# A change to a kernel

A Trainium2 kernel in raw Bass. Each change is traced through the code before it is run; then its result is given, and at the end why.

## The inputs

From the reference program:

~~~python
D_MODEL = 1024
BATCH = 1
SEQ = 256
DEPTH = 1
HEAD_DIM = 64
HEADS_PER_GROUP = 4
ATTN_GROUPS = ((128, 1), (512, 4), (2048, 16))
N_ATTN_HEADS = HEADS_PER_GROUP * len(ATTN_GROUPS)
ATTN_WIDTH = N_ATTN_HEADS * HEAD_DIM
KEYS_PER_QUERY = ATTN_GROUPS[0][0] // ATTN_GROUPS[0][1] + 1
MAX_WINDOW = max(w for w, _ in ATTN_GROUPS)
Q_BLOCK = 128
NEG_INF = -1e30
CONV_CH = 512
CONV_WIDTH = 31
N_BRANCHES = 2
IN_COLS = 2 * CONV_CH + 3 * ATTN_WIDTH + N_BRANCHES * D_MODEL
REL_BUCKETS = 32
REL_MAX_DISTANCE = 2048
PEER_HEADS = 8
PEER_N_KEYS = 128
PEER_N_EXPERTS = PEER_N_KEYS * PEER_N_KEYS
PEER_KEY_DIM = 256
PEER_TOPK = 16
TOKEN_CHUNK = 128
EPS = 1e-6
kernel_name = "hybrid_conv_dilattn_peer_block"
_drawn_inputs = setup_inputs
def setup_inputs(seed: int = 0) -> dict:
    key = jax.random.key(seed)
    ks = jax.random.split(key, 20)
    f32 = jnp.float32
    nrm = lambda k, shape, s: jax.random.normal(k, shape, f32) * s
    L, D = DEPTH, D_MODEL
    return {
        "x": nrm(ks[0], (BATCH, SEQ, D), 1.0),
        "w_in": nrm(ks[1], (L, D, IN_COLS), D ** -0.5),
        "conv_b_glu": nrm(ks[2], (L, 2 * CONV_CH), 0.02),
        "conv_dw_w": nrm(ks[3], (L, CONV_WIDTH, 1, CONV_CH), CONV_WIDTH ** -0.5),
        "conv_dw_b": nrm(ks[4], (L, CONV_CH), 0.02),
        "conv_ln_g": 1.0 + nrm(ks[5], (L, CONV_CH), 0.02),
        "conv_ln_b": nrm(ks[6], (L, CONV_CH), 0.02),
        "conv_w_proj": nrm(ks[7], (L, CONV_CH, D), CONV_CH ** -0.5),
        "conv_b_proj": nrm(ks[8], (L, D), 0.02),
        "q_norm_g": 1.0 + nrm(ks[9], (L, HEAD_DIM), 0.02),
        "k_norm_g": 1.0 + nrm(ks[10], (L, HEAD_DIM), 0.02),
        "rel_bias": nrm(ks[11], (REL_BUCKETS, N_ATTN_HEADS), 0.5),
        "attn_w_proj": nrm(ks[12], (L, ATTN_WIDTH, D), ATTN_WIDTH ** -0.5),
        "mix_w_out": nrm(ks[13], (L, D, D), D ** -0.5),
        "norm1_g": 1.0 + nrm(ks[14], (L, D), 0.02),
        "norm2_g": 1.0 + nrm(ks[15], (L, D), 0.02),
        "peer_w_q": nrm(ks[16], (L, D, PEER_HEADS * PEER_KEY_DIM), D ** -0.5),
        "peer_sub_keys": nrm(ks[17], (L, PEER_HEADS, 2, PEER_N_KEYS, PEER_KEY_DIM // 2), (PEER_KEY_DIM // 2) ** -0.5),
        "peer_u": nrm(ks[18], (L, PEER_N_EXPERTS, D), D ** -0.5),
        "peer_v": nrm(ks[19], (L, PEER_N_EXPERTS, D), 0.5),
    }
def setup_inputs(seed=0):
    import zlib
    import numpy as np
    out = dict(_drawn_inputs(seed))
    spreads = {}
    factors = {'q_norm_g': 5.217, 'k_norm_g': 6.511}
    for name, (base, spread) in spreads.items():
        noise = np.random.default_rng([zlib.crc32(name.encode()), seed]).standard_normal(out[name].shape)
        drawn = base * np.exp(spread * noise) if base else spread * noise
        out[name] = __import__('jax').numpy.asarray(drawn.astype(out[name].dtype))
    for name, factor in factors.items():
        out[name] = (out[name] * factor).astype(out[name].dtype)
    return out
~~~

## The kernel

This version passes the check below. Parts that the changes do not touch are left out, as marked.

~~~python
from contextlib import ExitStack
import numpy as np
import concourse.bass as bass
from concourse import mybir
F32 = mybir.dt.float32
F32R = mybir.dt.float32r
U32 = mybir.dt.uint32
F16 = mybir.dt.float16
ALU = mybir.AluOpType
ACT = mybir.ActivationFunctionType
AX = mybir.AxisListType
P = 128
D = 1024
T = 256
KB = D // P
TC = T // P
CONV_CH, TAPS = 512, 31
CB = CONV_CH // P
HEADS, HD = 12, 64
SLOTS, GROUPS = 4, 3
AW = HEADS * HD
AB = AW // P
WINDOWS = ((128, 1), (512, 4), (2048, 16))
BUCKETS, MAX_DISTANCE = 32, 2048
PH, NK, TOPK = 8, 128, 16
HALVES = 2 * PH
EPS = 1e-6
NEG = -1e30
LOWEST = -3.0e38
BW = 384
T_GLU, T_QK, T_V, T_GATE = 0, 8, 20, 26
T_ATT, T_CONV, T_MIX, T_WQ = 42, 48, 52, 60
N_FRONT = 76
N_U = N_V = NK
RING = 4
LEAD = 3
AHEAD = 2
SHIFT = 8
ACT_SHIFT = 24
CHUNK_STEPS = PH // 2 + 9
TOP_TILES = 48
EXP_TILE = 52
PICK_TILE = 60
HALF = NK // 2
GATE_SCALE = 2.0 ** 15
WARM_UP = 27
G_SHARED = N_FRONT + HALF + LEAD
TOK = 8
PAIR = 2
GROUPS_N = T // TOK
BIAS_AT = {6: (0, 1, 2)}
QSS_AT, KSS_AT, KB_AT = 16, 20, 22
SCORES_AT = {24: (0, 1), 25: (2, 3), 26: (4, 5), 27: (6, 7), 28: (8, 9), 30: (10, 11)}
WEIGHTS_AT = 32
SCALE_AT = {34: (0, 1, 2, 3), 36: (4, 5, 6, 7), 37: (8, 9), 38: (10, 11)}
TURN_AT = {37: (0, 1, 2, 3), 38: (4, 5, 6, 7), 39: (8, 9, 10, 11)}
ATTEND_AT = {38: (0, 1), 39: (2, 3), 40: (4, 5)}
LNSUM_AT, LNVAR_AT = 33, 37
RS2_AT = 2
XG_ACT = 5
NORM_AT = {2: (0, 1), 3: (2, 3), 4: (4, 5), 5: (6, 7)}
TAPS_IN = {8: 1, 9: 2, 10: 2, 11: 2, 12: 1, 13: 2, 14: 2, 15: 2, 16: 1, 17: 2, 18: 2, 19: 2, 20: 1, 21: 1, 22: 2,
           23: 1, 24: 1, 25: 1, 26: 1, 27: 1, 30: 1}
TAPS_AT = {}
for _n, _count in TAPS_IN.items():
    _first = sum(c for n, c in TAPS_IN.items() if n < _n)
    TAPS_AT[_n] = range(_first, _first + _count)
def jobs_in_order():
    order = []
    for n in range(T_ATT):
        if n < T_QK:
            order.append((("glu", n), n))
            if n == 2:
                order.append((("ssq1",), None))
        elif n < T_V:
            order.append((("qk", n - T_QK), n))
        elif n < T_GATE:
            order.append((("v", (n - T_V) // 2) if (n - T_V) % 2 else None, n))
        else:
            order.append((("gate", n - T_GATE), n))
        order += [(("bias", h), None) for h in BIAS_AT.get(n, ())]
        if n == QSS_AT:
            order.append((("qss",), None))
        if n == KSS_AT:
            order.append((("kss",), None))
# ... lines 86 to 108 left out
ORDER = jobs_in_order()
STEP_OF_JOB = {job: i + 1 for i, (job, _) in enumerate(ORDER) if job}
STEP_OF_TILE = {tile: i + 1 for i, (_, tile) in enumerate(ORDER) if tile is not None}
FRONT_STEPS = len(ORDER)
N_SC = 2 * HALVES // 4
JOBS = [job for job, _ in ORDER if job] + [("sc", j) for j in range(N_SC)]
_first_pT, _attn, _mix = [JOBS.index(job) for job in (("pT", 0), ("attn", 0), ("mix", 0))]
BANK_OF = {job: i % 6 if i < _first_pT else i % 7 if i < _attn else (i - _mix + 6) % 8 if i < _mix
           else 4 + (i - _mix + 2) % 4 for i, job in enumerate(JOBS)}
BY_DVE = ("glu", "kb", "score", "lnsum", "o", "conv", "attn", "mix", "wq")
def freed_by_dve(job):
    return job[0] in BY_DVE or (job[0] == "pT" and job[1] % 2 == 1)
FREED = {}
# ... lines 122 to 125 left out
PAIRS = [(0, 2), (1, 3), (4, 6), (5, 7), (8, 10), (9, 11)]
C_N1, C_N2, C_GLU, C_DW, C_DWB = 0, 8, 16, 24, 24 + CB * TAPS
C_LNG = C_DWB + CB
C_LNB = C_LNG + CB
C_BP = C_LNB + CB
C_QG = C_BP + KB
C_KG = C_QG + 1
N_COLS = C_KG + 1
def hybrid_block(nc, x_t, front, cols, rel_bias, onehot, sub_keys, u_tiles, v_tiles, out):
    bias_row = nc.dram_tensor("bias_row", (HEADS, BW), F32, kind="Internal").ap()
    toeplitz = nc.dram_tensor("toeplitz", (HEADS, P * BW), F32, kind="Internal").ap()
    with ExitStack() as ctx:
        def sb(name, shape, dt=F32, stack=ctx):
            return stack.enter_context(nc.sbuf_tensor(name, shape, dt))
        def sem(name):
            return ctx.enter_context(nc.semaphore(name))
        bank = [ctx.enter_context(nc.psum_tensor(f"bank{i}", [P, 512], F32)) for i in range(8)]
# ... lines 143 to 150 left out
        def tmp(name, shape, dt=F32):
            return sb(name, shape, dt, inner)
# ... lines 153 to 196 left out
        def part(t0, n):
            return act[:, t0:t0 + n, :].rearrange("p a t -> p (a t)")
        S = part(112, 16).rearrange("p (u n) -> p u n", n=NK)
# ... lines 200 to 216 left out
        yout = part(0, 8)
        raw_in = [sem(f"raw_in{i}") for i in range(RING)]
        x_in = [sem(f"x_in{i}") for i in range(2)]
        prm_in, rel_in, row_out, bias_out, bias_in, sk_in, y_out = [sem(s) for s in (
            "prm_in", "rel_in", "row_out", "bias_out", "bias_in", "sk_in", "y_out")]
# ... lines 222 to 251 left out
        a_hi, a_lo = sem("a_hi"), sem("a_lo")
        y_began, y_bank = sem("y_began"), sem("y_bank")
        y_dve, y_act = sem("y_dve"), sem("y_act")
        def wait(eng, s, value):
            if not isinstance(value, int) or value > 0:
                eng.wait_ge(s, value)
        def freed(eng, job):
            wait(eng, dve_evac if freed_by_dve(job) else act_evac, FREED[job])
        def job_done(eng, job):
            eng.wait_ge(pe_step, STEP_OF_JOB[job])
        def step_of(base, it, j):
            if isinstance(it, int) and base + 4 * it + j < N_FRONT:
                return STEP_OF_TILE[base + 4 * it + j]
            return it * 4 + (FRONT_STEPS + base + j - N_FRONT + 1)
        def slot_of(base, j):
            return (base + j) % RING
        def uses(base, it, j):
            return it + ((base + j) // RING + 1)
        def wait_raw(eng, base, it, j):
            eng.wait_ge(raw_in[slot_of(base, j)], uses(base, it, j) * 16)
        def split_hi(act_e, base, it, j):
            s = slot_of(base, j)
            wait_raw(act_e, base, it, j)
            if not (isinstance(it, int) and base + 4 * it + j < RING):
                wait(act_e, pe_step, step_of(base - 4, it, j))
            act_e.copy(hi[:, s, :], raw[:, s, :]).then_inc(hi_ready, 1)
        def by_dve(base, j):
            if base + j < 2:
                return True
            if U0 + LEAD <= base + j < G_SHARED:
                return False
            if base == V0 + LEAD:
                return True
            return slot_of(base, j) == 3 or (base + j >= G_SHARED and slot_of(base, j) == 1)
        def wait_lo(eng, base, it, j):
            eng.wait_ge(lo_ready[slot_of(base, j)], uses(base, it, j))
        def split_lo(eng, base, it, j):
            s = slot_of(base, j)
            eng.wait_ge(hi_ready, it * 4 + (base + j + 1))
            eng.tensor_tensor(lo[:, s, :], raw[:, s, :], hi[:, s, :].bitcast(F32), ALU.subtract)\
               .then_inc(lo_ready[s], 1)
        def whole(k, round_):
            return sq[:, k, :] if round_ else bank[6][:, T:2 * T] if k % 2 else bank[7][:, 0:T]
        def copy_pT(eng, copy, h):
            job_done(eng, ("pT", h))
            if h >= 4:
                job_done(eng, ("o", (h - 4) // 2))
            copy(pT[:, h % 4, :, :], bank[BANK_OF[("pT", h)]][:, 0:3 * P].rearrange("p (a n) -> p a n", a=3))\
                .then_inc(dve_evac if freed_by_dve(("pT", h)) else act_evac, 1)
        U0, V0 = N_FRONT, N_FRONT + N_U
        S_U, S_V = FRONT_STEPS, FRONT_STEPS + N_U
        block = ctx.enter_context(nc.Block())
        def store(eng, b):
            c, cols = b // 2, slice(b % 2 * 512, b % 2 * 512 + 512)
            eng.dma_start(out[c][:, cols], yout[:, 512 * b:512 * b + 512]).then_inc(y_out, 16)
        @block.sync
        def _(sp):
            for r in range(2):
                sp.dma_start(resid[:, 4 * r:4 * r + 4, :], x_t[:, 4 * r:4 * r + 4, :]).then_inc(x_in[r], 16)
            def load(src, base, it, j):
                if not (isinstance(it, int) and base + 4 * it + j < RING):
                    wait_lo(sp, base - 4, it, j)
                sp.dma_start(raw[:, slot_of(base, j), :], src).then_inc(raw_in[slot_of(base, j)], 16)
            for g in range(N_FRONT):
                load(front[g], g, 0, 0)
                if g == 2:
                    sp.dma_start(prm[:, KB:N_COLS], cols[:, KB:N_COLS]).then_inc(prm_in, 16)
                if g == 5:
                    sp.dma_start(oneh[:, :, :], onehot).then_inc(rel_in, 16)
                    sp.dma_start(relx[0:BUCKETS, :], rel_bias).then_inc(rel_in, 16)
                if g == 11:
                    freed(sp, ("bias", GROUPS - 1))
                    for i in range(GROUPS):
                        sp.dma_start(bias_row[SLOTS * i:SLOTS * (i + 1), :],
                                     p3[SLOTS * i:SLOTS * (i + 1), i, :]).then_inc(row_out, 16)
                if g == 13:
                    sp.wait_ge(row_out, 16 * GROUPS)
                if 13 <= g < 13 + HEADS // 2:
                    h = slice(2 * (g - 13), 2 * (g - 13) + 2)
                    sp.dma_start(toeplitz[h, :].rearrange("h (p w) -> p h w", w=BW),
                                 bias_row[h, :].unsqueeze(0).broadcast_to([P, 2, BW])).then_inc(bias_out, 16)
                if g == 20:
                    sp.wait_ge(bias_out, 16 * (HEADS // 2))
                if 20 <= g < 20 + HEADS // 2:
                    for h in (2 * (g - 20), 2 * (g - 20) + 1):
                        sp.dma_start(bias[:, h, :], toeplitz[h, P - 1:P - 1 + P * (BW - 1)].rearrange(
                            "(p w) -> p w", w=BW - 1)[:, 0:T]).then_inc(bias_in, 16)
                if g == T_MIX:
                    freed(sp, ("score", 11))
                    sp.dma_start(skT, sub_keys).then_inc(sk_in, 16)
            with sp.Fori(0, N_U // RING) as it:
                for j in range(RING):
                    load(u_tiles[it * RING + j], U0, it, j)
            with sp.Fori(0, N_V // RING) as it:
                for j in range(RING):
                    load(v_tiles[it * RING + j], V0, it, j)
            for b in range(3):
                sp.wait_ge((y_act, y_dve)[b % 2], b // 2 + 1)
                store(sp, b)
            sp.wait_ge(y_out, 16 * 4)
        @block.gpsimd
        def _(pool):
            pool.memset(relx[BUCKETS:BUCKETS + 1, :], NEG).then_inc(const, 1)
            pool.wait_ge(const, 1)
            pool.memset(ones[:, :], 1.0).then_inc(const, 1)
            pool.memset(ident[:, :], 0.0).then_inc(const, 1)
            pool.memset(u_pad[:, :, 0:TAPS - 1], 0.0).then_inc(const, 1)
            pool.memset(kmask[:, :], 0.0).then_inc(const, 1)
            pool.wait_ge(const, 5)
            for r in range(2):
                pool.memset(kmask[r * HD:(r + 1) * HD, HEADS - 2 + r:HEADS - 1 + r], 1.0).then_inc(const, 1)
                pool.wait_ge(const, 6 + r)
            pool.affine_select(out=ident[:, :], in_=ident[:, :], compare_op=ALU.not_equal, fill=1.0,
                               base=0, pattern=[[-1, P]], channel_multiplier=1).then_inc(const, 1)
            pool.iota(iota[:, :], pattern=[[1, TOPK]], base=0, channel_multiplier=0,
                      allow_small_or_imprecise_dtypes=True).then_inc(const, 1)
            def lo_of(g):
                if not by_dve(g, 0):
                    split_lo(pool, g, 0, 0)
            for g in range(N_FRONT + LEAD):
                lo_of(g)
            pool.wait_ge(y_began, 1)
            pool.wait_ge(normed, 2 * KB)
            pool.iota(iota_nk[:, :, :], pattern=[[1, NK], [0, PAIR]], base=0, channel_multiplier=0,
                      allow_small_or_imprecise_dtypes=True).then_inc(const, 1)
            for base, tiles in ((U0 + LEAD, HALF), (G_SHARED, HALF), (V0 + HALF + LEAD, N_V - RING - HALF)):
                with pool.Fori(0, tiles // RING) as it:
                    for j in range(RING):
                        if not by_dve(base, j):
                            split_lo(pool, base, it, j)
        @block.scalar
        def _(a):
            def split_norm(k, round_):
                a.wait_ge(normed, KB * round_ + k + 1)
                a.copy(nrm_hi[:, k, :], whole(k, round_)).then_inc(nhi, 1)
            def bias_rows(h):
                job_done(a, ("bias", h))
                a.copy(p3[0:HEADS, h, :], bank[BANK_OF[("bias", h)]][0:HEADS, 0:BW]).then_inc(act_evac, 1)
            a.dma_start(prm[:, C_N1:C_N1 + KB], cols[:, C_N1:C_N1 + KB]).then_inc(gain_in, 16)
            a.preload_act_table(ACT.Sqrt)
            a.wait_ge(gain_in, 16)
# ... lines 393 to 413 left out
            def exp_of(s):
                c, pair = divmod(s, len(PAIRS))
                w = P * (c + 1)
                a.wait_ge(score_max, s + 1)
                for h in PAIRS[pair]:
                    pr = p3[:, h, c * P:c * P + w]
                    col = c * HEADS + h
                    a.activation(pr, pr, ACT.Exp, bias=negm[:, col:col + 1],
                                 accum_out=lsum[:, col:col + 1]).then_inc(exps, 1)
            def evac_front(n):
# ... lines 424 to 429 left out
                elif n < T_V:
# ... lines 431 to 438 left out
                    a.activation(sq[:, i % KB, :], b, ACT.Square).then_inc(qk_sq, 1)
                    a.copy(qk[:, i, :], b).then_inc(act_evac, 1)
                elif n >= T_GATE:
                    i = n - T_GATE
                    job_done(a, ("gate", i))
                    a.copy(gsig[:, i, :], bank[BANK_OF[("gate", i)]][:, 0:T]).then_inc(act_evac, 1)
                if T_V <= n < T_GATE and (n - T_V) % 2:
                    i = (n - T_V) // 2
# ... lines 447 to 459 left out
            def copy_o(b):
                job_done(a, ("o", b))
                a.copy(o_hi[:, b, :], bank[BANK_OF[("o", b)]][:, 0:T]).then_inc(o_hi_ready, 1)
            for n in range(T_ATT):
                if n > 3:
# ... lines 465 to 472 left out
                if n == KSS_AT + 1:
                    a.wait_ge(rk_ready, 2)
                    a.copy(rk_parts[:, 0, :], rk).then_inc(rk_high, 1)
                evac_front(n)
                for i in SCORES_AT.get(n - 2, ()):
# ... lines 478 to 502 left out
            def gate_sigmoid(i):
                freed(a, ("gate", 2 * KB - 1))
                a.activation(gsig[:, 4 * i:4 * i + 4, :], gsig[:, 4 * i:4 * i + 4, :], ACT.Sigmoid)\
                 .then_inc(gates_ready, 1)
            for n in range(T_ATT, T_CONV):
# ... lines 508 to 512 left out
                if n == T_ATT + 2:
                    a.wait_ge(silu, CB)
                    a.copy(cu_hi[:, :, :], acc[:, :, :]).then_inc(cu_h, 1)
                if n in (T_ATT + 3, T_ATT + 4):
                    gate_sigmoid(n - T_ATT - 3)
# ... lines 518 to 520 left out
            for b in range(KB):
                if b % 2 == 0:
                    split_hi(a, T_CONV + b // 2 + LEAD, 0, 0)
                a.wait_ge(merged, b + 1)
                a.copy(nrm_hi[:, b, :], bank[BANK_OF[("conv", b)]][:, 0:T]).then_inc(m_hi, 1)
            split_hi(a, T_MIX + LEAD, 0, 0)
            for b in range(KB):
# ... lines 528 to 541 left out
            for j in range(N_SC):
                a.wait_ge(sc_ready, j + 1)
                a.copy(S[:, 4 * j:4 * j + 4, :], bank[BANK_OF[("sc", j)]][:, :].rearrange(
                    "p (u n) -> p u n", n=NK)).then_inc(act_evac, 1)
            def gelu(base_i, it, j):
                a.wait_ge(pe_step, it * 4 + (S_U + base_i + j + 1))
                a.activation(act[:, it * 4 + (base_i + j), :], bank[4 + j % 2][:, 0:T], ACT.Gelu).then_inc(gelu_done, 1)
# ... lines 549 to 561 left out
            def a_split(base_i, it, j):
                wait(a, pe_step, it * 4 + (S_V + base_i + j - 3))
                a.copy(act_hi[:, (base_i + j) % RING, :], act[:, it * 4 + (base_i + j), :]).then_inc(a_hi, 1)
            def key_round(it, last=False):
                for j in range(RING):
                    split_hi(a, U0 + HALF + LEAD, it, j)
                    if last and j == RING - 1:
                        a.wait_ge(gated, GROUPS_N)
                        a.wait_ge(blocks_free, 1)
                        for first_act in range(AHEAD):
                            a_split(first_act, 0, 0)
                    gelu(HALF, it, j)
# ... lines 574 to 577 left out
            for half in range(2):
                with a.Fori(0, HALF // RING - 1) as it:
                    for j in range(RING):
                        a_split(HALF * half + AHEAD, it, j)
                        split_hi(a, V0 + HALF * half + LEAD, it, j)
                for j in range(RING):
                    if half == 0 and j == RING - AHEAD:
                        a.wait_ge(gated, GROUPS_N * 2)
                    if half == 0 or j < RING - AHEAD:
                        a_split(HALF * (half + 1) - RING + AHEAD, 0, j)
                    if half == 0 or j == 0:
                        split_hi(a, V0 + HALF * (half + 1) - RING + LEAD, 0, j)
            for i, b in enumerate((0, 2, 3)):
                a.wait_ge(y_bank, b + 1)
                a.copy(yout[:, 512 * b:512 * b + 512], bank[b][:, :]).then_inc(y_act, 1)
            a.wait_ge(y_act, 3)
            store(a, 3)
        @block.vector
        def _(dve):
            links = [0]
            def link(ins):
                links[0] += 1
                ins.then_inc(chain, 1)
                dve.wait_ge(chain, links[0])
            def lo_of(g):
                if by_dve(g, 0):
                    split_lo(dve, g, 0, 0)
            def normalise(gain, round_, ks):
                def lower(k):
                    dve.wait_ge(nhi, KB * round_ + k + 1)
                    dve.tensor_tensor(nrm_lo[:, k, :], whole(k, round_), nrm_hi[:, k, :].bitcast(F32), ALU.subtract)\
                       .then_inc(nlo, 1)
# ... lines 610 to 620 left out
            def x_lo(k):
                dve.wait_ge(xhi, k + 1)
                i, gain = k % KB, (C_N1, C_N2)[k // KB] + k % KB
                dve.scalar_tensor_tensor(out=xg_lo[:, i, :], in0=resid[:, i, :], scalar=prm[:, gain:gain + 1],
                                         in1=xg_hi[:, i, :].bitcast(F32), op0=ALU.mult, op1=ALU.subtract)\
                   .then_inc(xlo, 1)
# ... lines 627 to 630 left out
                x_lo(k)
            for k in range(XG_ACT, KB):
                dve.tensor_scalar(xg_hi[:, k, :], resid[:, k, :], prm[:, C_N1 + k:C_N1 + k + 1], None, ALU.mult)\
                   .then_inc(xhi, 1)
                x_lo(k)
            lo_of(0)
            lo_of(1)
            for i in range(2):
                part_ = bank[6 + i][:, :].rearrange("p (k t) -> p k t", t=T)
                dve.wait_ge(squared, 2 + i)
                dve.tensor_tensor(part_ if i else sq[:, 0:2, :], sq[:, 2 * i:2 * i + 2, :], part_, ALU.add)\
                   .then_inc(pair_sums, 1)
            lo_of(3)
            dve.wait_ge(pair_sums, 2)
            dve.tensor_tensor(sq[:, 0:2, :], sq[:, 0:2, :], part_, ALU.add).then_inc(pair_sums, 1)
            dve.wait_ge(prm_in, 16)
            dve.tensor_tensor(gains[:, :], prm[:, C_QG:C_QG + 1], prm[:, C_KG:C_KG + 1], ALU.mult).then_inc(gains_ready, 1)
            freed(dve, ("ssq1",))
            dve.reciprocal(rs[:, 0, 0:T], rs[:, 0, 0:T]).then_inc(rs_ready, 1)
            dve.wait_ge(rs_ready, 1)
            dve.tensor_copy(bank[6][:, 0:T], rs[:, 0, 0:T]).then_inc(rs_ready, 1)
            def times_rs(n, to):
                job_done(dve, ("glu", n))
                dve.tensor_tensor(to, bank[BANK_OF[("glu", n)]][:, 0:T], rs[:, 0, 0:T], ALU.mult).then_inc(dve_evac, 1)
            def glu(b):
                value = bank[BANK_OF[("glu", 2 * b + 1)]][:, 0:T]
                job_done(dve, ("glu", 2 * b + 1))
                dve.tensor_tensor(value, value, rs[:, 0, 0:T], ALU.mult).then_inc(value_scaled, 1)
                dve.wait_ge(value_scaled, b + 1)
                dve.wait_ge(sig_ready, b + 1)
                dve.scalar_tensor_tensor(out=u_pad[:, b, TAPS - 1:], in0=value, scalar=prm[:, C_GLU + b:C_GLU + b + 1],
                                         in1=sig[:, b, :], op0=ALU.add, op1=ALU.mult).then_inc(dve_evac, 1)
            def conv_tap(w):
                for b in range(CB):
# ... lines 665 to 667 left out
                    if w == 0:
                        dve.wait_ge(const, 4)
                        freed(dve, ("glu", 2 * b + 1))
                        dve.tensor_scalar(part_sum, src, wt, prm[:, C_DWB + b:C_DWB + b + 1], ALU.mult, ALU.add)\
                           .then_inc(tap, 1)
# ... lines 673 to 676 left out
            def k_norm(i):
                two = qk[:, AB + 2 * i:AB + 2 * i + 2, :].rearrange("p a t -> p (a t)")
                job_done(dve, ("kb", i))
                if i == 0:
                    dve.wait_ge(gains_ready, 1)
                dve.scalar_tensor_tensor(out=two, in0=two, scalar=gains[:, 0:1], in1=bank[BANK_OF[("kb", i)]][:, :],
                                         op0=ALU.mult, op1=ALU.mult).then_inc(dve_evac, 1)
            def score(s):
# ... lines 685 to 687 left out
                job_done(dve, ("score", s))
                for r, h in enumerate(PAIRS[pair]):
                    col = c * HEADS + h
                    ins = dve.scalar_tensor_tensor(out=p3[:, h, c * P:c * P + w],
# ... lines 692 to 699 left out
            def group_weights():
                dve.wait_ge(lns, 1)
                link(dve.tensor_tensor(lse[:, :], lnl[:, :], negm[:, :], ALU.subtract))
                lse4 = lse[:, :].rearrange("p (c g s) -> p c s g", c=TC, g=GROUPS)
                for c in range(TC):
                    link(dve.tensor_reduce(gmax[:, c * SLOTS:(c + 1) * SLOTS], lse4[:, c], AX.X, ALU.max))
                for c in range(TC):
                    l3 = lse[:, c * HEADS:(c + 1) * HEADS].rearrange("p (g s) -> p g s", g=GROUPS)
                    m3 = gmax[:, c * SLOTS:(c + 1) * SLOTS].unsqueeze(1).broadcast_to([P, GROUPS, SLOTS])
                    dve.tensor_tensor(l3, l3, m3, ALU.subtract).then_inc(wexp, 1)
            def group_factors():
                dve.wait_ge(lns, 2)
                ew4 = ew[:, :].rearrange("p (c g s) -> p c s g", c=TC, g=GROUPS)
                for c in range(TC):
                    link(dve.tensor_reduce(gsum[:, c * SLOTS:(c + 1) * SLOTS], ew4[:, c], AX.X, ALU.add))
                for c in range(TC):
                    z3 = zz[:, c * HEADS:(c + 1) * HEADS].rearrange("p (g s) -> p g s", g=GROUPS)
                    l3 = lsum[:, c * HEADS:(c + 1) * HEADS].rearrange("p (g s) -> p g s", g=GROUPS)
                    g3 = gsum[:, c * SLOTS:(c + 1) * SLOTS].unsqueeze(1).broadcast_to([P, GROUPS, SLOTS])
                    link(dve.tensor_tensor(z3, l3, g3, ALU.mult))
                link(dve.reciprocal(fac[:, :], zz[:, :]))
                link(dve.tensor_tensor(fac[:, :], fac[:, :], ew[:, :], ALU.mult))
            def scale_probs(h):
                for c in range(TC):
                    pr = p3[:, h, c * P:(c + 1) * P + c * P]
                    col = c * HEADS + h
                    dve.scalar_tensor_tensor(out=pr, in0=pr, scalar=fac[:, col:col + 1], in1=bank[7][:, 0:P * (c + 1)],
                                             op0=ALU.mult, op1=ALU.mult).then_inc(scaled, 1)
            def low_o(b):
                dve.wait_ge(o_hi_ready, b + 1)
                dve.tensor_tensor(o_lo[:, b, :], bank[BANK_OF[("o", b)]][:, 0:T], o_hi[:, b, :].bitcast(F32),
                                  ALU.subtract).then_inc(dve_evac, 1)
            def attention_after(n):
                for b in ATTEND_AT.get(n, ()):
                    low_o(b)
                for h in TURN_AT.get(n, ()):
                    if freed_by_dve(("pT", h)):
                        copy_pT(dve, dve.tensor_copy, h)
# ... lines 738 to 809 left out
            def low_merged(b):
                dve.wait_ge(m_hi, b + 1)
                dve.tensor_tensor(nrm_lo[:, b, :], bank[BANK_OF[("conv", b)]][:, 0:T], nrm_hi[:, b, :].bitcast(F32),
                                  ALU.subtract).then_inc(dve_evac, 1)
# ... lines 814 to 840 left out
            def times_rs2(u):
                job_done(dve, ("wq", u))
                dve.tensor_tensor(qT[:, u, :], bank[BANK_OF[("wq", u)]][:, 0:T], rs[:, 0, 0:T], ALU.mult)\
                   .then_inc(dve_evac, 1)
# ... lines 845 to 873 left out
            def candidates(c):
                t3 = topv[:, c * HALVES:(c + 1) * HALVES, :]
                link(dve.tensor_tensor(cand[:, :, :].rearrange("p h (a b) -> p h a b", a=TOPK),
                                       t3[:, 0::2, :].unsqueeze(3).broadcast_to([P, PH, TOPK, TOPK]),
                                       t3[:, 1::2, :].unsqueeze(2).broadcast_to([P, PH, TOPK, TOPK]), ALU.add))
# ... lines 879 to 926 left out
            def softmax_gates():
                dve.wait_ge(gexp, 1)
                e3 = ex[:, :].rearrange("p (u k) -> p u k", k=TOPK)
                link(dve.tensor_reduce(zs[:, 0, :], e3, AX.X, ALU.add))
                link(dve.reciprocal(zs[:, 1, :], zs[:, 0, :]))
                dve.tensor_tensor(gate[:, :, :].rearrange("p c (u k) -> p (c u) k", k=TOPK), e3,
                                  zs[:, 1, :].unsqueeze(2).broadcast_to([P, TC * PH, TOPK]), ALU.mult)\
                   .then_inc(gate_ready, 1)
# ... lines 935 to 956 left out
                def at(x, m):
                    return x.rearrange("p (a b) -> p a b", b=PAIR).unsqueeze(2).broadcast_to([P, TOK // PAIR, m, PAIR])
                def every_pair(x, m):
                    return x.unsqueeze(1).broadcast_to([P, TOK // PAIR, m, PAIR])
# ... lines 961 to 971 left out
            def multiply(half, it, g):
                n = it * 2 + (half * GROUPS_N + g)
                wait(dve, gate_mm, n + 1)
                av = act[:, half * HALF:(half + 1) * HALF, bass.ds(it * (2 * TOK) + g * TOK, TOK)]
                gv = bank[6 + g][:, 0:TOK * HALF].rearrange("p (q n) -> p n q", q=TOK)
                dve.scalar_tensor_tensor(out=av, in0=gv, scalar=1.0 / GATE_SCALE, in1=av, op0=ALU.mult, op1=ALU.mult)\
                   .then_inc(gated, 1)
            def low_part(base_i, it, j):
                dve.wait_ge(a_hi, it * 4 + (base_i + j + 1))
                s = (base_i + j) % RING
                dve.tensor_tensor(act_lo[:, s, :], act[:, it * 4 + (base_i + j), :], act_hi[:, s, :].bitcast(F32),
                                  ALU.subtract).then_inc(a_lo, 1)
            def gate_body(half, it, first=False, last=False):
                base = U0 + HALF if half == 0 else V0
                for j in range(RING):
                    if j == 0 and first:
                        dve.wait_ge(gelu_done, HALF * (half + 1))
                    if half == 1 and not (last and j >= RING - AHEAD):
                        low_part(AHEAD, it, j)
                    if first and j % 2 == 0:
                        multiply(half, it, j // 2)
                    elif j == 0:
                        multiply(half, it, 0)
                        multiply(half, it, 1)
                    if first and j in (1, 2):
                        one_hots(half, it, 1 + j)
                    elif not first and j in (1, 2) and not last:
                        one_hots(half, it, 1 + j)
                    elif j in (1, 2) and last and half == 0:
# ... lines 1001 to 1006 left out
            for half in range(2):
                if half == 0:
                    one_hots(0, 0, 0)
                    one_hots(0, 0, 1)
                gate_body(half, 0, first=True)
                with dve.Fori(1, HALF // RING - 1) as it:
                    gate_body(half, it)
                gate_body(half, HALF // RING - 1, last=True)
            for first_act in range(AHEAD):
                low_part(HALF + first_act, 0, 0)
            with dve.Fori(0, HALF // RING - 1) as it:
                for j in range(RING):
                    low_part(HALF + AHEAD, it, j)
                    if by_dve(V0 + HALF + LEAD, j):
                        split_lo(dve, V0 + HALF + LEAD, it, j)
            for j in range(RING - AHEAD):
                low_part(N_V - RING + AHEAD, 0, j)
                if j == 0:
                    split_lo(dve, V0 + N_V - 1, 0, 0)
            dve.wait_ge(y_bank, 2)
            dve.tensor_copy(yout[:, 512:D], bank[1][:, :]).then_inc(y_dve, 1)
        @block.tensor
        def _(pe):
            done = [0]
            def step(ins):
                done[0] += 1
                ins.then_inc(pe_step, 1)
            def start(job):
                before = [other for other in JOBS[:JOBS.index(job)] if BANK_OF[other] == BANK_OF[job]]
                if before:
                    freed(pe, before[-1])
                return bank[BANK_OF[job]]
            def product(dst, s, units, vec_hi, vec_lo, base, it, j, first=True, last=True):
                wait_lo(pe, base, it, j)
                n = len(units)
                for i, (u, k) in enumerate(units):
                    for p_, (w_, x_) in enumerate(((hi, vec_hi), (hi, vec_lo), (lo, vec_hi))):
                        ins = pe.matmul(dst, w_[:, s, u * P:(u + 1) * P], x_[:, k, :],
                                        start=first and i == 0 and p_ == 0, stop=last and i == n - 1 and p_ == 2)
                return ins
            def full(n, job, vec_hi=nrm_hi, vec_lo=nrm_lo):
                b = start(job)
                return product(b[:, 0:T], n % RING, [(k, k) for k in range(KB)], vec_hi, vec_lo, n, 0, 0)
            def bias_row(h):
                b = start(("bias", h))
                step(pe.matmul(b[0:HEADS, 0:BW], relx[:, :], oneh[:, h, :], start=True, stop=True))
# ... lines 1053 to 1055 left out
            pe.wait_ge(const, 7)
            def high_products(b, n):
                pe.wait_ge(hi_ready, n + 1)
                for k in range(KB):
                    pe.wait_ge(xlo, k + 1)
                    for x_ in (xg_hi, xg_lo):
                        pe.matmul(b[:, 0:T], hi[:, n, k * P:(k + 1) * P], x_[:, k, :],
                                  start=k == 0 and x_ is xg_hi, stop=False)
            def low_products(b, n):
                wait_lo(pe, n, 0, 0)
                for k in range(KB):
                    ins = pe.matmul(b[:, 0:T], lo[:, n, k * P:(k + 1) * P], xg_hi[:, k, :],
                                    start=False, stop=k == KB - 1)
                step(ins)
            def first_tiles():
                b0, b1, b2 = [start(("glu", n)) for n in range(3)]
                high_products(b0, 0)
                high_products(b1, 1)
                low_products(b0, 0)
                low_products(b1, 1)
                high_products(b2, 2)
                low_products(b2, 2)
                b = start(("ssq1",))
                pe.wait_ge(pair_sums, 3)
                for k in range(2):
                    ins = pe.matmul(b[:, 0:T], ones[:, :], sq[:, k, :], start=k == 0, stop=k == 1)
                step(ins)
            def two_tiles(jobs, tiles, parts_ready, vec_hi, vec_lo):
                banks = [start(job) for job in jobs]
                for k in range(KB):
                    parts_ready(k)
                    for b, n in zip(banks, tiles):
                        ins = product(b[:, 0:T], n % RING, [(k, k)], vec_hi, vec_lo, n, 0, 0,
                                      first=k == 0, last=k == KB - 1)
                        if k == KB - 1:
                            step(ins)
            def q_sums(c):
                b = start(("qss",)) if c == 0 else bank[BANK_OF[("qss",)]]
                if c == 0:
                    pe.wait_ge(qk_sq, AB)
                for i in range(AB):
                    col = c * HEADS + 2 * i
                    ins = pe.matmul(b[:, col:col + 2], sq[:, i, c * P:(c + 1) * P], kmask[:, HEADS - 2:HEADS],
                                    start=c == 0 and i == 0, stop=True, skip_group_check=True)
                if c == TC - 1:
                    step(ins)
            def k_sums():
                b = start(("kss",))
                pe.wait_ge(qk_sq, 2 * AB)
                for i in range(AB):
                    ins = pe.matmul(b[0:HEADS, 0:T], kmask[:, HEADS - 2 - 2 * i:2 * HEADS - 2 - 2 * i],
                                    sq[:, (AB + i) % KB, :], start=i == 0, stop=i == AB - 1)
                step(ins)
            def spread_k(i):
                b = start(("kb", i))
                pe.wait_ge(rk_ready, 3)
                for r in range(2):
                    for p_ in range(2):
                        ins = pe.matmul(b[:, r * T:(r + 1) * T], ksel[:, 2 * i + r, :], rk_parts[:, p_, :],
                                        start=r == 0 and p_ == 0, stop=p_ == 1, skip_group_check=True)
                step(ins)
# ... lines 1117 to 1129 left out
            def scores(two):
# ... lines 1131 to 1134 left out
                for r in range(2):
                    for b, s in zip(banks, two):
                        h = PAIRS[s % len(PAIRS)][r]
                        rows = slice((h % 2) * HD, (h % 2 + 1) * HD)
                        ins = pe.matmul(b[:, r * w:(r + 1) * w], qk[rows, h // 2, c * P:(c + 1) * P],
                                        qk[rows, AB + h // 2, 0:w], start=r == 0, stop=True, skip_group_check=True)
                        if r:
                            step(ins)
            def turn(h):
                b = start(("pT", h))
                pe.wait_ge(scaled, 2 * h + 2)
                pe.wait_ge(const, 8)
                for r in range(3):
                    ins = pe.transpose(b[:, r * P:(r + 1) * P], p3[:, h, r * P:(r + 1) * P], ident[:, :])
                step(ins)
            def attend(bl):
                b = start(("o", bl))
                for r in range(2):
                    freed(pe, ("pT", 2 * bl + r))
                for part_, (c, cols, first, last) in enumerate(((0, slice(0, P), True, True), (0, slice(P, T), True, False),
                                                                (1, slice(P, T), False, True))):
                    for r in range(2):
                        h = 2 * bl + r
                        ins = pe.matmul(b[r * HD:(r + 1) * HD, cols], v[:, c, h * HD:(h + 1) * HD], pT[:, h % 4, part_, :],
                                        start=first, stop=last, skip_group_check=True)
                step(ins)
# ... lines 1161 to 1254 left out
            def u_tile(base_i, it, j, last=False):
                wait(pe, gelu_done, it * 4 + (base_i + j - 1))
                b, units = bank[4 + j % 2][:, 0:T], [(k, k) for k in range(KB)]
                if last:
                    product(b, j, units[:RING], nrm_hi, nrm_lo, U0 + base_i, it, j, last=False).then_inc(blocks_free, 1)
                    ins = product(b, j, units[RING:], nrm_hi, nrm_lo, U0 + base_i, it, j, first=False)
                else:
                    ins = product(b, j, units, nrm_hi, nrm_lo, U0 + base_i, it, j)
                ins.then_inc(pe_step, 1)
            def gates(half, it, g):
                n = it * 2 + (half * GROUPS_N + g)
                pe.wait_ge(spread, n * 2 + 2)
                for q in range(TOK):
                    for i in range(2):
                        ins = pe.matmul(bank[6 + g][:, q * HALF:(q + 1) * HALF], ohA[:, g, q // PAIR, :, q % PAIR],
                                        ohB[:, g, q // PAIR, i, :, q % PAIR], start=i == 0, stop=i == 1, skip_group_check=True)
                ins.then_inc(gate_mm, 1)
# ... lines 1272 to 1290 left out
            def groups_ahead(it, j):
                first = isinstance(it, int) and it == 0
                return ((0, 1) if j == 0 else ()) if not first else ((j // 2,) if j % 2 == 0 else ())
            def u_and_gates(it, last=False):
                for j in range(RING):
                    for g in groups_ahead(it, j):
                        gates(0, it, g)
                    u_tile(HALF, it, j, last and j == RING - 1)
# ... lines 1299 to 1302 left out
            def v_tile(base_i, it, j):
                wait_lo(pe, V0 + base_i, it, j)
                pe.wait_ge(a_hi, it * 4 + (base_i + j + 1))
                for a_, products in ((act_hi, (hi, lo)), (act_lo, (hi,))):
                    if a_ is act_lo:
                        pe.wait_ge(a_lo, it * 4 + (base_i + j + 1))
                    for c in range(TC):
                        for v_ in products:
                            for half in range(2):
                                ins = pe.matmul(bank[2 * c + half][:, :], a_[:, j, c * P:(c + 1) * P],
                                                v_[:, j, half * 512:(half + 1) * 512],
                                                start=False, stop=False, skip_group_check=True)
                ins.then_inc(pe_step, 1)
            def v_and_gates(it):
                for j in range(RING):
                    for g in groups_ahead(it, j):
                        gates(1, it, g)
                    v_tile(0, it, j)
            v_and_gates(0)
            with pe.Fori(1, HALF // RING) as it:
                v_and_gates(it)
            with pe.Fori(0, HALF // RING - 1) as it:
                for j in range(RING):
                    v_tile(HALF, it, j)
            for j in range(RING - 2):
                v_tile(N_V - RING, 0, j)
            for b in range(4):
                c, cols = b // 2, slice(b % 2 * 512, b % 2 * 512 + 512)
                for j in (RING - 2, RING - 1):
                    wait_lo(pe, V0 + N_V - RING, 0, j)
                    pe.wait_ge(a_hi, N_V - RING + j + 1)
                    pe.wait_ge(a_lo, N_V - RING + j + 1)
                    for a_, v_ in ((act_hi, hi), (act_hi, lo), (act_lo, hi)):
                        ins = pe.matmul(bank[b][:, :], a_[:, j, c * P:(c + 1) * P], v_[:, j, cols],
                                        start=False, stop=j == RING - 1 and a_ is act_lo, skip_group_check=True)
                ins.then_inc(y_bank, 1)
def bucket_rows():
    n = 255 - np.arange(BW)
    exact = BUCKETS // 2
    nf = np.maximum(n, 1).astype(np.float32)
    large = exact + (np.log(nf / np.float32(exact)) / np.float32(np.log(MAX_DISTANCE / exact))
                     * np.float32(BUCKETS - exact)).astype(np.int32)
    bucket = np.where(n < exact, n, np.minimum(large, BUCKETS - 1))
    rows = np.zeros((BUCKETS + 1, GROUPS, BW), np.float32)
    for g, (window, dilation) in enumerate(WINDOWS):
        valid = (n >= 0) & (n <= window) & (n % dilation == 0)
        rows[np.where(valid, bucket, BUCKETS), g, np.arange(BW)] = 1.0
    return rows
def kernel(**inputs):
# ... lines 1352 to 1354 left out
    def tiles(w, blocks):
        k = w.shape[0] // P
        return w.reshape(k, P, -1, P).transpose(2, 0, 1, 3)[blocks].reshape(-1, 8, P, P)\
                .transpose(0, 2, 1, 3).reshape(-1, P, 8 * P)
    glu = [b for pair in zip(range(CB, 2 * CB), range(CB)) for b in pair]
    n_in = a["w_in"].shape[2] // P
    n_v = 2 * CB + 2 * AB
    w_v = a["w_in"][0][:, n_v * P:(n_v + AB) * P].reshape(KB, P, AB // 2, 2, P).transpose(2, 0, 3, 1, 4)\
        .reshape(-1, 8, P, P).transpose(0, 2, 1, 3).reshape(-1, P, 8 * P)
    front = np.concatenate([
        tiles(a["w_in"][0], glu + list(range(2 * CB, n_v))),
        w_v,
        tiles(a["w_in"][0], list(range(n_v + AB, n_in))),
# ... lines 1368 to 1372 left out
    def col(x):
        return x.reshape(-1, P).T
    cols = np.concatenate([
# ... lines 1376 to 1378 left out
        np.tile(a["q_norm_g"][0], 2)[:, None], np.tile(a["k_norm_g"][0], 2)[:, None],
    ], axis=1)
    arrays = {
        "x_t": a["x"][0].T.reshape(KB, P, T).transpose(1, 0, 2),
        "front": front,
        "cols": cols,
        "rel_bias": a["rel_bias"],
        "onehot": bucket_rows(),
# ... lines 1387 to 1392 left out
    args = [nc.dram_tensor(k, x.shape, mybir.dt.from_np(x.dtype), kind="ExternalInput").ap()
            for k, x in arrays.items()]
    y = nc.dram_tensor("y", (TC, P, D), F32, kind="ExternalOutput").ap()
# ... lines 1396 to 1399 left out
~~~

## The check

Each version is built for the chip and then run in the instruction-level simulator with its race detector on. The run must end, and the outputs must be finite and agree with the reference within bounds. A version can fail by a data race, a semaphore race, a deadlock, NaN or inf, wrong values, a read of memory that it has not written, or a refusal by the build. The simulator fills memory that was never written with NaN and refuses most reads of bytes that still belong to an earlier tile.

## Change 1, to the kernel above

~~~diff
--- before.py
+++ after.py
@@ -301,9 +301,9 @@
         U0, V0 = N_FRONT, N_FRONT + N_U
         S_U, S_V = FRONT_STEPS, FRONT_STEPS + N_U
         block = ctx.enter_context(nc.Block())
-        def store(eng, b):
-            c, cols = b // 2, slice(b % 2 * 512, b % 2 * 512 + 512)
-            eng.dma_start(out[c][:, cols], yout[:, 512 * b:512 * b + 512]).then_inc(y_out, 16)
+        def store(eng, b, first=0, end=512):
+            c, cols = b // 2, slice(b % 2 * 512 + first, b % 2 * 512 + end)
+            eng.dma_start(out[c][:, cols], yout[:, 512 * b + first:512 * b + end]).then_inc(y_out, 16)
         @block.sync
         def _(sp):
             for r in range(2):
@@ -348,7 +348,9 @@
             for b in range(3):
                 sp.wait_ge((y_act, y_dve)[b % 2], b // 2 + 1)
                 store(sp, b)
-            sp.wait_ge(y_out, 16 * 4)
+            sp.wait_ge(y_act, 3)
+            store(sp, 3, 0, 256)
+            sp.wait_ge(y_out, 16 * 5)
         @block.gpsimd
         def _(pool):
             pool.memset(relx[BUCKETS:BUCKETS + 1, :], NEG).then_inc(const, 1)
@@ -587,11 +589,16 @@
                         a_split(HALF * (half + 1) - RING + AHEAD, 0, j)
                     if half == 0 or j == 0:
                         split_hi(a, V0 + HALF * (half + 1) - RING + LEAD, 0, j)
-            for i, b in enumerate((0, 2, 3)):
+            for b in (0, 2):
                 a.wait_ge(y_bank, b + 1)
                 a.copy(yout[:, 512 * b:512 * b + 512], bank[b][:, :]).then_inc(y_act, 1)
-            a.wait_ge(y_act, 3)
-            store(a, 3)
+            a.wait_ge(y_bank, 4)
+            a.copy(yout[:, 512 * 3:512 * 3 + 256], bank[3][:, 0:256]).then_inc(y_act, 1)
+            a.wait_ge(y_bank, 5)
+            a.copy(yout[:, 512 * 3 + 256:512 * 3 + 384], bank[3][:, 256:384]).then_inc(y_act, 1)
+            a.wait_ge(y_act, 4)
+            a.wait_ge(y_dve, 2)
+            store(a, 3, 256)
         @block.vector
         def _(dve):
             links = [0]
@@ -1025,6 +1032,8 @@
                     split_lo(dve, V0 + N_V - 1, 0, 0)
             dve.wait_ge(y_bank, 2)
             dve.tensor_copy(yout[:, 512:D], bank[1][:, :]).then_inc(y_dve, 1)
+            dve.wait_ge(y_bank, 5)
+            dve.tensor_copy(yout[:, 512 * 3 + 384:2 * D], bank[3][:, 384:512]).then_inc(y_dve, 1)
         @block.tensor
         def _(pe):
             done = [0]
@@ -1326,16 +1335,21 @@
                     v_tile(HALF, it, j)
             for j in range(RING - 2):
                 v_tile(N_V - RING, 0, j)
-            for b in range(4):
-                c, cols = b // 2, slice(b % 2 * 512, b % 2 * 512 + 512)
+            def last_tiles(b, first, end):
+                c = b // 2
+                cols = slice(b % 2 * 512 + first, b % 2 * 512 + end)
                 for j in (RING - 2, RING - 1):
                     wait_lo(pe, V0 + N_V - RING, 0, j)
                     pe.wait_ge(a_hi, N_V - RING + j + 1)
                     pe.wait_ge(a_lo, N_V - RING + j + 1)
                     for a_, v_ in ((act_hi, hi), (act_hi, lo), (act_lo, hi)):
-                        ins = pe.matmul(bank[b][:, :], a_[:, j, c * P:(c + 1) * P], v_[:, j, cols],
+                        ins = pe.matmul(bank[b][:, first:end], a_[:, j, c * P:(c + 1) * P], v_[:, j, cols],
                                         start=False, stop=j == RING - 1 and a_ is act_lo, skip_group_check=True)
                 ins.then_inc(y_bank, 1)
+            for b in range(3):
+                last_tiles(b, 0, 512)
+            last_tiles(3, 0, 256)
+            last_tiles(3, 256, 512)
 def bucket_rows():
     n = 255 - np.arange(BW)
     exact = BUCKETS // 2
~~~

### Trace

1. The hunks, in order.
- `store` gains `first` and `end`; they slice `out[c]` columns and `yout` columns, and each call still adds 16 to `y_out`.
- Sync tail: adds `wait_ge(y_act, 3)` and `store(sp, 3, 0, 256)`; the final wait on `y_out` goes from 64 to 80.
- Scalar tail: whole copies of banks 0 and 2; bank 3 is copied as `[:, 0:256]` after `y_bank` 4 and `[:, 256:384]` after `y_bank` 5; then waits on `y_act` 4 and `y_dve` 2 and `store(a, 3, 256)`. The old `wait_ge(y_act, 3)` and `store(a, 3)` go.
- Vector tail: new `tensor_copy` of `bank[3][:, 384:512]` into `yout[:, 1920:2048]` after `y_bank` 5, incrementing `y_dve`.
- Tensor tail: `last_tiles(b, first, end)`; banks 0 to 2 whole, bank 3 in two halves, five increments of `y_bank`.

2. The matmul slices. `last_tiles(0, 0, 512)`: c = 0, `cols` 0:512. `last_tiles(1, 0, 512)`: c = 0, `cols` 512:1024. `last_tiles(2, 0, 512)`: c = 1, `cols` 0:512. `last_tiles(3, 0, 256)`: c = 1, `cols` 512:768, output `bank[3][:, 0:256]`. `last_tiles(3, 256, 512)`: `cols` 768:1024, output `bank[3][:, 256:512]`. Moving width and output width are both 256. The stationary operand is `a_[:, j, 128:256]`, 128 columns, so the output spans all 128 partitions, all four quadrants. Each half receives six matmuls: j = 2, 3 times three products.

3. Does the split disturb accumulation? Every matmul in `last_tiles` has `start=False`, so none clears written-bits. The Trainium skill, PSUM — Partial Sum Buffer, states that the last-matmul flag has no effect on the bits, so the `stop` at the end of the first half leaves columns 256:512 accumulating onto what `v_tile` left. Each column of bank 3 gets the same six addends as before. The lines that first open banks 0 to 3 are left out and the diff does not touch them.

4. Counting `y_bank`. The `ins.then_inc(y_bank, 1)` sits on the last matmul of each call: 1 after bank 0, 2 after bank 1, 3 after bank 2, 4 after the first half of bank 3, 5 after the second half. One engine increments it, and the Trainium skill, TensorE: Matmul & The Clock Gate, states that matmuls start and finish in program order, so each value has one meaning. Waits: scalar 1, 3, 4, 5; vector 2, 5. All are reachable, since the waits inside `last_tiles` (`wait_lo`, `a_hi` at 127 and 128, `a_lo` at 127 and 128) are the old ones met already for b = 0.

5. Counting `y_act` and `y_dve`. Scalar: 1 (bank 0), 2 (bank 2), 3 (bank 3, 0:256), 4 (bank 3, 256:384). Vector: 1 (bank 1), 2 (bank 3, 384:512). Sync loop: b = 0 waits `y_act` 1, b = 1 waits `y_dve` 1, b = 2 waits `y_act` 2; the new store waits `y_act` 3. Scalar waits `y_act` 4 and `y_dve` 2. Each semaphore has a single incrementing engine, and the largest waits equal the totals 4 and 2. No cycle: vector waits only on the tensor engine, scalar on tensor and vector, sync on scalar and vector.

6. Coverage of `yout` and `out`. `yout = part(0, 8)` has 8 × 256 = 2048 columns. Block 3 is 1536:2048, written as 1536:1792 (scalar), 1792:1920 (scalar, 128 wide from 256:384) and 1920:2048 (vector, `2 * D` = 2048, 128 wide from 384:512). `store(sp, 3, 0, 256)` reads 1536:1792 into `out[1][:, 512:768]` behind `y_act` 3, its writer's increment. `store(a, 3, 256)` reads 1792:2048 into `out[1][:, 768:1024]` behind `y_act` 4 and `y_dve` 2, both of its writers. The destinations are disjoint and fill the block. Five DMAs give 80, which matches `16 * 5`, and only the full count is waited for. The byte ranges are right.

7. Is `yout` free when the new copies write it? It overlays `act[:, 0:8, :]`, last read by `a_split` on scalar and `low_part` on vector. The new copies wait for `y_bank` 4 or 5, whose matmuls stand behind `a_hi` 128 and `a_lo` 128, the final increments of those readers. That chain orders the old reads before the new writes. Operands are fp32 PSUM reads into SBUF by scalar and vector, one PSUM input each, which both engines may do.

8. First suspicion: does the scalar read of `bank[3][:, 0:256]` overlap tensor writes to bank 3? The copy starts once `y_bank` reaches 4. The tensor engine's next instructions after that increment are `last_tiles(3, 256, 512)`: waits on `lo_ready`, `a_hi`, `a_lo`, all satisfied earlier, then six matmuls into `bank[3][:, 256:512]`. No wait on `y_act` appears in the tensor block's tail. So the increment to 4 releases the scalar read at the moment the second half's matmuls stream into the same bank, on all four quadrants. The Trainium skill, PSUM — Partial Sum Buffer, states that two different engines on one bank and quadrant at once collide even when their columns are disjoint, raising an error and corrupting reads, and that guarding must go by bank and quadrant, not by address. In the old code the bank 3 read followed the last write to that bank; here nothing orders the pair. This is a bank conflict.

9. Second suspicion: do scalar and vector read bank 3 together? `a.wait_ge(y_bank, 5)` precedes the copy of 256:384 and `dve.wait_ge(y_bank, 5)` precedes the copy of 384:512. Both are released by the same increment. The scalar wait on `y_dve` 2 comes after its copy, and the vector engine never waits on `y_act`. By the rule in step 8, which includes read against read, this pair collides too. The vector copy is also unordered with the scalar copy of 0:256, which may still run when `y_bank` reaches 5.

10. Remaining neighbours. The scalar copy of bank 2 (after 3) and the vector copy of bank 1 (after 2) run beside matmuls on banks 3 and 2 respectively, different banks in each case. Consecutive scalar copies write disjoint columns of `yout`, and the scalar DMA waits on its own engine's `y_act` 4 before reading. No tensor is allocated, so space is unchanged.

11. Weighing. Shapes, counts and coverage are consistent, so neither a hang nor a missing range is forecast. Two unordered pairs exist on bank 3, on every schedule, since no semaphore links them: first the scalar read of columns 0:256 against the matmuls into 256:512, then the scalar and vector reads released by `y_bank` 5. The columns are disjoint, so a check that compared bytes only would see no overlap; that is the room left for a pass. The forecast is a failure as a PSUM bank conflict, met first at `a.copy(..., bank[3][:, 0:256])`.

Verdict before the run: it fails with a data race (chance of passing: 10 in 100).

### Result

The version failed with a data race.

~~~text
PsumBankConflict: PSUM bank conflict (core 0): Activation READ(bank3) and the earlier PE WRITE(bank3) both use PSUM bank 3, partitions 0-31, and nothing orders them: the earlier instruction is PE instruction #7680 and engine Activation is only synchronized with PE instructions through #7674.
Prior Instruction I-6870 :  PE Matmult out=[dt.float32@bank3_set+256:[[512, 128], [1, 256]]] in=[dt.float32r@hi_set+3840:[[4096, 128], [1, 256]], dt.float32r@norm_space_set+1944:[[4104, 128], [1, 128]]] start_tensor_calc=False stop_tensor_calc=True tile_size=(128, 128) tile_position=(0, 0)  update:S[y_bank]++1
Current Instruction I-1506 : ACT TensorCopy wait:S[y_bank]>=4 out=[dt.float32@act_set+1536:[[32768, 128], [1, 256]]] in=[dt.float32@bank3_set:[[512, 128], [1, 256]]]  update:S[y_act]++1
~~~

## Trying a fix

Step 8: the message's ACT read of bank 3 (`y_bank` >= 4) meets PE #7680, the second half's last matmul; ACT is synchronized only through #7674, six earlier. Cure: PE waits for that copy. Step 9's read pair needs `y_act` 4 on the vector engine.

~~~diff
--- before.py
+++ after.py
@@ -1034,4 +1034,5 @@
             dve.tensor_copy(yout[:, 512:D], bank[1][:, :]).then_inc(y_dve, 1)
             dve.wait_ge(y_bank, 5)
+            dve.wait_ge(y_act, 4)
             dve.tensor_copy(yout[:, 512 * 3 + 384:2 * D], bank[3][:, 384:512]).then_inc(y_dve, 1)
         @block.tensor
@@ -1350,4 +1351,5 @@
                 last_tiles(b, 0, 512)
             last_tiles(3, 0, 256)
+            pe.wait_ge(y_act, 3)
             last_tiles(3, 256, 512)
 def bucket_rows():
~~~

Bank 3 now goes PE, scalar, PE, scalar, vector, each step behind its predecessor's increment, while the first half's store may still overlap the second half's matmuls. No cycle arises: `y_act` 3 needs `y_bank` 4, which precedes the new PE wait, and `y_act` 4 needs only `y_bank` 5. Totals stay 5, 4, 2 and 80. A pass is likely; the remaining risk is a race elsewhere in the tail that the first report hid. Chance of passing: 91 in 100.

The patched version passed the check.

The pass confirms that the two waits together remove the reported conflict without a deadlock or a count error. It does not show that `dve.wait_ge(y_act, 4)` was needed, since no run had it left out; the patched version was not run on a chip. The patch cures the fault. It gives up the overlap of the scalar copy of `bank[3][:, 0:256]` with the second half's matmuls and the overlap of the last two copies of bank 3 with each other.

## Why change 1 failed

The deciding rule is the one that step 8 cites: accesses by two engines are kept apart per bank and quadrant, even on disjoint columns. Before the change, the copy of bank 3 in the tail waited for the last matmul into the whole bank, and only the scalar engine read that bank there. On a chip, colliding accesses raise an error and readers mostly get wrong data.

The trace in hindsight. The forecast was right, and step 8 decided it. One count is short: step 11 says two unordered pairs exist on bank 3, but step 9 had already named a third, the vector copy of `bank[3][:, 384:512]` against the scalar copy of `bank[3][:, 0:256]`. The result settles the doubt in step 11: the check goes by bank and partitions, so disjoint columns do not pass. Step 9's pairs were not tested: the failing run stopped at the first conflict, and the patched version orders them. Step 3 rested on left-out lines for the opening of banks 0 to 3.

To carry over. When a PSUM bank's evacuation is split by columns to start earlier, check that each read is ordered against every matmul into that bank on the same quadrants, those into other columns included, and that reads of that bank by two engines on the same quadrants are ordered with each other.
